# A change to a kernel

A Trainium2 kernel in Tile for eight cores. Each change is traced through the code before it is run; then its result is given, and at the end why.

## The inputs

From the reference program:

~~~python
D_MODEL = 1024
BATCH = 1
SEQ = 512
DEPTH = 1
GDN_HEADS = 8
GDN_DK = 128
GDN_DV = 128
GDN_CONV = 4
GDN_CHUNK = 64
FOX_HEADS = 8
FOX_DH = 128
FOX_BLOCK = 128
D_FF = 4 * D_MODEL
EPS = 1e-6
GDN_QK_W = GDN_HEADS * GDN_DK
GDN_V_W = GDN_HEADS * GDN_DV
FOX_W = FOX_HEADS * FOX_DH
IN_SPLITS = (GDN_QK_W, GDN_QK_W, GDN_V_W, GDN_V_W, GDN_HEADS, GDN_HEADS,
             FOX_W, FOX_W, FOX_W, FOX_HEADS, D_MODEL, D_MODEL)
N_IN = sum(IN_SPLITS)
kernel_name = "hybrid_gdn_fox_gated_merge_block"
_drawn_inputs = setup_float32
def setup_float32(seed: int = 0) -> dict:
    key = jax.random.key(0)
    ks = jax.random.split(key, 20)
    f32 = jnp.float32
    def nrm(k, shape, fan_in):
        return jax.random.normal(k, shape, f32) * (fan_in ** -0.5)
    def gain(k, shape):
        return 1.0 + 0.02 * jax.random.normal(k, shape, f32)
    dt = jnp.exp(jax.random.uniform(ks[5], (DEPTH, GDN_HEADS), f32,
                                    minval=float(np.log(1e-3)), maxval=float(np.log(1e-1))))
    return {
        "x": jax.random.normal(ks[0], (BATCH, SEQ, D_MODEL), f32),
        "norm_mix_g": gain(ks[1], (DEPTH, D_MODEL)),
        "w_in": nrm(ks[2], (DEPTH, D_MODEL, N_IN), D_MODEL),
        "gdn_conv_w": nrm(ks[3], (DEPTH, GDN_CONV, 2 * GDN_QK_W + GDN_V_W), GDN_CONV),
        "gdn_a_log": jnp.log(jax.random.uniform(ks[4], (DEPTH, GDN_HEADS), f32, minval=1.0, maxval=16.0)),
        "gdn_dt_bias": dt + jnp.log(-jnp.expm1(-dt)),
        "gdn_norm_g": gain(ks[6], (DEPTH, GDN_DV)),
        "fox_q_norm_g": gain(ks[7], (DEPTH, FOX_DH)),
        "fox_k_norm_g": gain(ks[8], (DEPTH, FOX_DH)),
        "fox_f_bias": jax.random.uniform(ks[9], (DEPTH, FOX_HEADS), f32, minval=2.0, maxval=6.0),
        "w_proj_gdn": nrm(ks[10], (DEPTH, GDN_V_W, D_MODEL), GDN_V_W),
        "w_proj_fox": nrm(ks[11], (DEPTH, FOX_W, D_MODEL), FOX_W),
        "w_out": nrm(ks[12], (DEPTH, D_MODEL, D_MODEL), D_MODEL),
        "norm_mlp_g": gain(ks[13], (DEPTH, D_MODEL)),
        "w_up": nrm(ks[14], (DEPTH, D_MODEL, D_FF), D_MODEL),
        "w_down": nrm(ks[15], (DEPTH, D_FF, D_MODEL), D_FF),
    }
def setup_float32(seed=0):
    import zlib
    import numpy as np
    out = dict(_drawn_inputs(seed))
    spreads = {}
    factors = {'norm_mix_g': 4.378,
     'gdn_norm_g': 8.0,
     'fox_q_norm_g': 8.0,
     'fox_k_norm_g': 8.0,
     'norm_mlp_g': 12.158}
    for name, (base, spread) in spreads.items():
        noise = np.random.default_rng([zlib.crc32(name.encode()), seed]).standard_normal(out[name].shape)
        drawn = base * np.exp(spread * noise) if base else spread * noise
        out[name] = __import__('jax').numpy.asarray(drawn.astype(out[name].dtype))
    for name, factor in factors.items():
        out[name] = (out[name] * factor).astype(out[name].dtype)
    return out
def setup_inputs():
    return {k: jnp.asarray(v).astype(jnp.bfloat16) for k, v in setup_float32(0).items()}
~~~

## The kernel

This version passes the check below. Parts that the changes do not touch are left out, as marked.

~~~python
import numpy as np
import ml_dtypes
import concourse.bass as bass
import concourse.tile as tile
from concourse import mybir
from concourse.libnrt import PhysicalAddress, get_dma_mask_from_physical, logical_to_physical_core_id
BF = mybir.dt.bfloat16
F32 = mybir.dt.float32
ALU = mybir.AluOpType
AF = mybir.ActivationFunctionType
AX = mybir.AxisListType
EPS = 1e-6
EIGHT = ("core_a", "core_b", "hbm")
GROUPS = [list(range(8))]
NEG = -1e30
def input_shard_spec():
    return {
        "gdn_a_log": (None, EIGHT),
        "gdn_dt_bias": (None, EIGHT),
        "fox_f_bias": (None, EIGHT),
        "w_proj_gdn": (None, None, "hbm"),
        "w_proj_fox": (None, None, "hbm"),
        "w_up": (None, None, "hbm"),
        "w_down": (None, None, "hbm"),
    }
def _consts():
    s = np.arange(128)[:, None]
    c = np.arange(128)[None, :]
    eye = np.eye(128, dtype=np.float32)
    ones = np.ones((128, 128), np.float32)
    parts = [eye, ones, np.where(s > c, NEG, 0.0), np.where(c > s, 1e30, 0.0)]
    for b in (1, 2, 4, 8, 16, 32, 64):
        parts.append(((s // (2 * b) == c // (2 * b)) & ((s // b) % 2 == 0) & ((c // b) % 2 == 1)).astype(np.float32))
    cb = np.concatenate(parts, axis=1).astype(ml_dtypes.bfloat16)
    return np.ascontiguousarray(cb)
def kernel(tc, ins, outs):
    nc = tc.nc
    V, S, P, T = nc.vector, nc.scalar, nc.gpsimd, nc.tensor
# ... lines 39 to 42 left out
    def wcols(off):
        return w_in[0, :, bass.ds(pid * 128 + off, 128)].rearrange("(k p) c -> p k c", p=128)
    with tc.sbuf_pool(name="sb", bufs=1) as pool, tc.psum_pool(name="ps", bufs=1) as pp:
        def sb(shape, dt, name, tag=None, bufs=1):
            if tag is None:
                return pool.tile(shape, dt, name=name)
            return pool.tile(shape, dt, name=name, tag=tag, bufs=bufs)
        def bank(tag, bufs):
            def f(dt=F32):
                shape = [128, 512] if dt == F32 else [128, 8, 128]
                return pp.tile(shape, dt, name="p_" + tag, tag=tag, bufs=bufs)
            return f
        class OrderedPE:
            prev = None
            on = False
            def chain(self, i):
                if self.on:
                    if self.prev is not None:
                        tc.add_manual_dep(i.ins, self.prev.name, mybir.DependencyInfo(mybir.DependencyClass.NoSync, mybir.DependencyReason.DATA), reason="pe order")
                    self.prev = i.ins
                return i
            def matmul(self, *a, **k):
                return self.chain(nc.tensor.matmul(*a, **k))
            def transpose(self, *a, **k):
                return self.chain(nc.tensor.transpose(*a, **k))
        T = OrderedPE()
        PJ, GD, FX, TN = bank("pj", 2), bank("gd", 3), bank("fx", 2), bank("tn", 1)
# ... lines 70 to 75 left out
        onef = sb([128, 128], F32, "onef")
# ... lines 77 to 104 left out
        def load_w(n, off):
            nonlocal wi
            if n != "gb":
                wt[n] = wta[:, wi]
                wi += 1
            return sy.dma_start(out=wt[n][:, :, :], in_=wcols(off))
        load_w("k", 1024)
        sy.dma_start(out=wab[:], in_=kp(w_in[0, :, 4096:4112]))
# ... lines 113 to 118 left out
        for i, n in enumerate(("gdn_dt_bias", "fox_f_bias", "gdn_a_log")):
            P.dma_start(out=hs[:, i:i + 1], in_=ins[n][0:1, 0:1].to_broadcast([128, 1]))
        P.dma_start(out=vec[16:17, :], in_=ins["fox_q_norm_g"][:, :])
        P.dma_start(out=vec[17:18, :], in_=ins["fox_k_norm_g"][:, :])
# ... lines 123 to 128 left out
        for n, off in (("fk", 5136), ("fq", 4112), ("fv", 6160), ("z", 3072), ("ga", 7192), ("gb", 8216)):
            lastw.append(load_w(n, off))
        eye = cb[:, 0:128]
        oneb = cb[:, 128:256]
        negm = cb[:, 256:384]
        negt = cb[:, 384:512]
        def lmask(i):
            return cb[:, 512 + 128 * i:640 + 128 * i]
        dstG = [sb([128, 8, 128], BF, f"dstG{i}") for i in range(2)]
        dstB = sb([128, 8, 128], BF, "dstB")
# ... lines 139 to 162 left out
        def a2a(dst, src, sem):
            inc = cc.remote_dma_broadcast_einops(dst, src, remote_sem=sem, rearrange="R p S f -> S p R f")
            cc.wait_inc(sem, inc, acquire=[dst])
        def ev(h, o, i):
            return S.activation(o, i, AF.Copy) if h else V.tensor_copy(o, i)
        with tc.collective(replica_groups=GROUPS, shared_outs=[dstG[0][:], dstG[1][:], dstB[:], dstA[:], mP[:]], sems=6) as cc:
            pw_ = FX()
# ... lines 170 to 172 left out
            def keep_warm(n):
                pw = FX()
                for i in range(n):
                    T.matmul(pw[:], zero[:, 0:128], zero[:], start=(i == 0), stop=(i == n - 1))
# ... lines 177 to 183 left out
            def sq_a(t):
                S.activation(sqj[:, 0:512], xr[:, t, 0:512], AF.Square, scale=1.0 / 32, accum_out=xs[:, 0, t:t + 1])
            def sq_v(t):
                return V.scalar_tensor_tensor(sqj2[:, 0:512], xr[:, t, 512:1024], 1.0 / 1024, xr[:, t, 512:1024], op0=ALU.mult, op1=ALU.mult, accum_out=xs[:, 1, t:t + 1])
            rxi = []
            def root(ts2):
                rxi.append(V.scalar_tensor_tensor(rx[:, ts2], xs[:, 0, ts2], EPS, xs[:, 1, ts2], op0=ALU.add, op1=ALU.add))
                return P.tensor_tensor(rx[:, ts2], rx[:, ts2], nhp[:, 0:2], op=ALU.pow)
            for t in range(4):
                sq_a(t)
# ... lines 194 to 198 left out
            def after(f):
                nonlocal behind
                with tc.issue_after(behind.ins):
                    behind = f()
            def diag(t):
                after(lambda: V.tensor_scalar(dgx[:, t, :], eye, rx[:, t:t + 1], None, op0=ALU.mult))
            diag(0)
            diag(1)
# ... lines 207 to 209 left out
            pv = TN()
            T.matmul(pv[:, 0:8], vec[0:8, :], eye[0:8, 0:8], start=True, stop=True)
            after(lambda: V.tensor_copy(mixg[:], pv[:, 0:8]))
            def turn(px_, tt, kk):
                for k2 in range(2):
                    k = 2 * kk + k2
                    for t2 in range(2):
                        T.matmul(px_[:, k2 * 256 + t2 * 128:k2 * 256 + t2 * 128 + 128], xr[:, 2 * tt + t2, k * 128:(k + 1) * 128], dgx[:, 2 * tt + t2, :], start=True, stop=True)
            def evac(px_, tt, kk):
                nonlocal last_uT
                tsl = slice(tt * 256, tt * 256 + 256)
                if kk % 2 == 0:
                    after(lambda: V.tensor_tensor(uT[:, 2 * kk:2 * kk + 2, tsl], px_[:].rearrange("p (k t) -> p k t", k=2),
                                                  mixg[:, 2 * kk:2 * kk + 2].unsqueeze(2).to_broadcast([128, 2, 256]), op=ALU.mult))
                    last_uT = behind
                else:
                    for k2 in range(2):
                        S.activation(uT[:, 2 * kk + k2, tsl], px_[:, k2 * 256:k2 * 256 + 256], AF.Copy, scale=mixg[:, 2 * kk + k2:2 * kk + k2 + 1])
            last_uT = None
            for kk in range(4):
                px_ = PJ() if kk < 2 else GD()
                turn(px_, 0, kk)
                if kk == 2:
# ... lines 233 to 236 left out
            for kk in range(4):
                px_ = (GD, FX, PJ, PJ)[kk]()
                turn(px_, 1, kk)
                evac(px_, 1, kk)
            pks = []
            def khalf(h):
                pk = FX()
                pks.append(pk)
                for k in (0, 1, 4, 5, 2, 3, 6, 7):
                    T.matmul(pk[:, 0:256], wt["k"][:, k, :], uT[:, k, 256 * h:256 * h + 256], start=(k == 0), stop=(k == 7))
# ... lines 247 to 253 left out
            def late(out, in_):
                ld = sy.dma_start(out=out, in_=in_)
                tc.add_manual_dep(ld.ins, chain[-3].ins.name, mybir.DependencyInfo(mybir.DependencyClass.Sync, mybir.DependencyReason.DATA), reason="pace")
                chain.append(ld)
# ... lines 258 to 264 left out
            def load_up(c):
                for u, roff in enumerate(sides):
                    late(wu[:, 4 * u:4 * u + 4, c * 512:(c + 1) * 512], kp(ins["w_up"][0, bass.ds(roff, 512), c * 512:(c + 1) * 512]))
# ... lines 268 to 270 left out
            def load_down(u):
                for k in range(0, 16, 4):
                    late(wd[u][:, k:k + 4, :], kp(ins["w_down"][0, bass.ds(dsides[u] + k * 128, 512), :]))
            tn0 = TN()
            pv2 = GD()[:, 0:32]
            wc = sb([128, 8, 3], BF, "wc")
            wab4 = wab[:].rearrange("p k (u h) -> p k u h", u=2)
            with tc.issue_after(last_pow.ins):
                P.tensor_copy(wc[:, :, 0:2], wab4[:, :, :, bass.ds(pg, 1)].rearrange("p k u h -> p k (u h)"))
                P.tensor_copy(wc[:, :, 2:3], wff[:, :, bass.ds(pg, 1)])
            T.matmul(pv2, vec[0:32, :], eye[0:32, 0:32], start=True, stop=True)
            vt = sb([128, 32], F32, "vt")
            V.tensor_copy(vt[:], pv2)
# ... lines 284 to 299 left out
            for i in range(4, 8):
                V.tensor_scalar(dg[:, i, :], eye, hcw[:, i:i + 1], None, op0=ALU.mult)
            with tc.issue_after(last_pow.ins):
                for i in (0, 1, 2, 3, 8, 9, 10, 11):
                    dgp = P.tensor_scalar(dg[:, i, :], eye, hcw[:, i:i + 1], None, op0=ALU.mult)
            with tc.issue_after(dgp.ins):
                xflat = xr[:].rearrange("p t d -> p (t d)")
# ... lines 307 to 310 left out
            hl_ins = {}
            def split(src, n, name):
                hl = sb([128, 2, n], BF, "hl" + name)
                V.tensor_copy(hl[:, 0, :], src)
                hl_ins[name] = V.tensor_tensor(hl[:, 1, :], src, hl[:, 0, :], op=ALU.subtract)
                return hl
            trib = sb([128, 128], BF, "trib")
            def col_bc(out, hl, t, rhs, start, stop):
                for u in range(2):
                    T.matmul(out, hl[:, u, t:t + 1].to_broadcast([128, 128]), rhs, start=(start and u == 0), stop=(stop and u == 1))
            def proj(pj, n, ks):
                for k in ks:
                    T.matmul(pj[:], wt[n][:, k, :], uT[:, k, :], start=(k == 0), stop=(k == 7))
            def proj_tok(pj, n, t):
                for k in range(8):
                    T.matmul(pj[:, t * 128:(t + 1) * 128], uT[:, k, t * 128:(t + 1) * 128], wt[n][:, k, :], start=(k == 0), stop=(k == 7))
            ch, pads, th_ins, ch_ins, pad_ins = {}, {}, {}, {}, {}
            def pad_of(n, pj, pe):
                pads[n] = sb([128, 515], BF, "pad" + n, "pad", 2)
                with tc.issue_after(ch_ins["k"].ins):
                    V.memset(pads[n][:, 0:3], 0.0)
                pad_ins[n] = ev(pe, pads[n][:, 3:515], pj[:])
            def conv(pc, ci, n, taps):
                for i in taps:
                    T.matmul(pc[:], dg[:, ci * 4 + i, :], pads[n][:, i:i + 512], start=(i == 0), stop=(i == 3))
            def silu(pc, n):
                th = sb([128, 512], BF, "th" + n, "th", 2)
                th_ins[n] = S.activation(th[:], pc[:], AF.Tanh)
                ch[n] = sb([128, 512], BF, "c" + n)
                for sl in ([slice(0, 512)] if n == "k" else [slice(0, 256), slice(256, 512)]):
                    ch_ins[n] = V.scalar_tensor_tensor(ch[n][:, sl], th[:, sl], 1.0, pc[:, sl], op0=ALU.add, op1=ALU.mult)
            def tok_sums(sq, lo):
                for t in range(4):
                    T.matmul(tn0[:, lo + t:lo + t + 1], sq[:, t * 128:(t + 1) * 128], oneb[:, 0:1], start=True, stop=True)
            def abf(ts_):
                for t in ts_:
                    for k in range(8):
                        T.matmul(tn0[:, t * 3:t * 3 + 3], uT[:, k, t * 128:(t + 1) * 128], wc[:, k, :], start=(k == 0), stop=(k == 7))
            pads["k"] = sb([128, 515], BF, "padk", "pad", 2)
            V.memset(pads["k"][:, 0:3], 0.0)
            def khalf_pad(h):
                khalf(h)
                V.tensor_copy(pads["k"][:, 3 + 256 * h:259 + 256 * h], pks[h][:, 0:256])
            abf((0, 1))
            khalf_pad(0)
            abf((2, 3))
            xx = sb([128, 2, 4], F32, "xx")
            pav = tn0[:, 0:12].rearrange("p (t u) -> p u t", u=3)
            V.tensor_scalar(xx[:, 0, :], pav[:, 0, :], hsf[:, 0:1], None, op0=ALU.add)
            V.tensor_scalar(xx[:, 1, :], pav[:, 2, :], hsf[:, 1:2], -1.0, op0=ALU.add, op1=ALU.mult)
            bb = sb([128, 4], F32, "bb")
            bb_i = V.tensor_copy(bb[:], pav[:, 1, :])
            with tc.issue_after(bb_i.ins):
                V.tensor_scalar(trib[:], negm, 0.0, None, op0=ALU.is_ge)
                V.tensor_scalar(trif[:], negm, 0.0, None, op0=ALU.is_ge)
            spx = sb([128, 2, 4], F32, "spx")
            sp_ins = S.activation(spx[:], xx[:], AF.Softplus)
            gg = sb([128, 4], F32, "gg")
            gg_i = V.tensor_scalar(gg[:], spx[:, 0, :], ea[:, 0:1], -1.0, op0=ALU.mult, op1=ALU.mult)
            hlg = split(gg[:], 4, "g")
            pre = sb([128, 8], F32, "pre")
            beta = sb([128, 4], F32, "beta")
            khalf_pad(1)
            kT = ch["k"] = sb([128, 512], BF, "ck")
            thk = sb([128, 512], BF, "thk", "th", 2)
            sqk = sb([128, 512], BF, "sqk", "sqs", 2)
            pG = tn0[:, 16:28]
            def kconv(h):
                sl = slice(256 * h, 256 * h + 256)
                pc = GD()[:, 0:256]
                for i in range(4):
                    T.matmul(pc, dg[:, 4 + i, :], pads["k"][:, 256 * h + i:256 * h + i + 256], start=(i == 0), stop=(i == 3))
                th_ins["k"] = S.activation(thk[:, sl], pc, AF.Tanh)
                ch_ins["k"] = V.scalar_tensor_tensor(kT[:, sl], thk[:, sl], 1.0, pc, op0=ALU.add, op1=ALU.mult)
            kconv(0)
            nG_after = ch_ins["k"]
            kconv(1)
            T.matmul(pG[:, 0:4], trif[:], gg[:], start=True, stop=True)
            T.matmul(pG[:, 8:12], onef[:], gg[:], start=True, stop=True)
            with tc.issue_after(ch_ins["k"].ins):
                for h in range(2):
                    sl = slice(256 * h, 256 * h + 256)
                    V.tensor_tensor(sqk[:, sl], kT[:, sl], kT[:, sl], op=ALU.mult)
            pq = PJ()
            with tc.issue_after(th_ins["k"].ins):
                S.activation(beta[:], bb[:], AF.Tanh, scale=0.5)
            with tc.issue_after(ch_ins["k"].ins):
                V.tensor_scalar(beta[:], beta[:], -0.5, -0.5, op0=ALU.mult, op1=ALU.add)
            nG = sb([128, 4], F32, "nG")
            with tc.issue_after(nG_after.ins):
                V.tensor_scalar(nG[:], pG[:, 0:4], -1.0, None, op0=ALU.mult)
            pge = FX()
            for t in range(4):
                col_bc(pge[:, t * 128:(t + 1) * 128], hlg, t, trib[:], True, False)
                T.matmul(pge[:, t * 128:(t + 1) * 128], eye, negm, start=False, stop=True)
            E = sb([128, 4, 128], BF, "E")
            for t in range(4):
                E_ins = S.activation(E[:, t, :], pge[:, t * 128:(t + 1) * 128], AF.Exp, bias=nG[:, t:t + 1])
            pkk = GD()
            for t in range(4):
                sl = slice(t * 128, (t + 1) * 128)
                T.matmul(pkk[:, sl], kT[:, sl], kT[:, sl], start=True, stop=True)
            tok_sums(sqk, 32)
            proj(pq, "q", range(0, 8))
            pv_ = PJ()
            sske = sb([128, 4], F32, "sske")
            V.tensor_scalar(sske[:], tn0[:, 32:36], EPS, None, op0=ALU.add)
            rk2 = sb([128, 4], F32, "rk2")
            V.reciprocal(rk2[:], sske[:])
            br = sb([128, 4], F32, "br")
            nbr = sb([128, 4], F32, "nbr")
            y_ins = V.tensor_tensor(nbr[:], rk2[:], beta[:], op=ALU.mult)
            irk = sb([128, 4], F32, "irk")
            Un = sb([128, 4, 128], BF, "Un")
            Ult = sb([128, 7, 4, 128], BF, "Ult", "Ult")
            Ul = [Ult[:, i] for i in range(7)]
            eye4 = eye.unsqueeze(1).to_broadcast([128, 2, 128])
            Yf = sb([128, 4, 128], BF, "Yf")
            YY = [None, None]
            XX = [None, None]
            def mask_level(eng, i, h):
                return eng.tensor_tensor(Ul[i][:, 2 * h:2 * h + 2, :], Un[:, 2 * h:2 * h + 2, :], lmask(i).unsqueeze(1).to_broadcast([128, 2, 128]), op=ALU.mult)
            def u_tile(t):
                with tc.issue_after(y_ins.ins):
                    return V.scalar_tensor_tensor(Un[:, t, :], pkk[:, t * 128:(t + 1) * 128], nbr[:, t:t + 1], E[:, t, :], op0=ALU.mult, op1=ALU.mult)
            def first(h):
                px = GD()
                for t in range(2):
                    T.matmul(px[:, t * 128:(t + 1) * 128], Ul[0][:, 2 * h + t, :], eye, start=True, stop=False)
                    T.matmul(px[:, t * 128:(t + 1) * 128], eye, eye, start=False, stop=True)
                XX[h] = sb([128, 2, 128], BF, f"X0{h}", f"X{h}", 2)
                return ev(1, XX[h][:], px[:, 0:256])
            for t in range(3):
                y_ins = u_tile(t)
            with tc.issue_after(y_ins.ins):
                y_ins = mask_level(V, 0, 0)
            y_ins = u_tile(3)
            with tc.issue_after(y_ins.ins):
                y_ins = mask_level(V, 0, 1)
            for h in range(2):
                YY[h] = sb([128, 2, 128], BF, f"Y0{h}", f"Y{h}", 2)
                with tc.issue_after(y_ins.ins):
                    y_ins = V.tensor_tensor(YY[h][:], Ul[0][:, 2 * h:2 * h + 2, :], eye4, op=ALU.add)
            proj(pv_, "v", (0,))
            first(0)
            proj(pv_, "v", (1, 2))
            x_i = first(1)
            with tc.issue_after(x_i.ins):
                pad_of("q", pq, 1)
            with tc.issue_after(y_ins.ins):
                V.tensor_scalar(br[:], nbr[:], -1.0, None, op0=ALU.mult)
            with tc.issue_after(y_ins.ins):
                mask_level(V, 1, 1)
            mk = mask_level(P, 1, 0)
            for i in range(2, 7):
                for h in range(2):
                    with tc.issue_after(mk.ins):
                        mk = mask_level(P, i, h)
                if i == 3:
                    with tc.issue_after(mk.ins):
                        mk = P.tensor_tensor(irk[:], sske[:], hp[:], op=ALU.pow)
            proj(pv_, "v", (3, 4, 5, 6, 7))
            pad_of("v", pv_, 1)
            V.memset(pre[:, 0:1], 0.0)
            V.tensor_copy(pre[:, 1:2], spx[:, 1, 0:1])
            V.tensor_tensor(pre[:, 2:3], spx[:, 1, 0:1], spx[:, 1, 1:2], op=ALU.add)
            V.tensor_tensor(pre[:, 3:4], pre[:, 2:3], spx[:, 1, 2:3], op=ALU.add)
            V.tensor_copy(pre[:, 4:8], spx[:, 1, :])
            hlp = split(pre[:], 8, "p")
            G = sb([128, 4], F32, "G")
            V.tensor_copy(G[:], pG[:, 0:4])
            eG = sb([128, 4], F32, "eG")
            S.activation(eG[:], pG[:, 0:4], AF.Exp)
            decl = sb([128, 4], F32, "decl")
            S.activation(decl[:], pG[:, 8:12], AF.Exp)
            dG = sb([128, 4], F32, "dG")
            with tc.issue_after(y_ins.ins):
                V.tensor_tensor(dG[:], pG[:, 8:12], G[:], op=ALU.subtract)
            S.activation(dG[:], dG[:], AF.Exp)
            eGb = sb([128, 512], BF, "eGb")
            brd = sb([128, 4], F32, "brd")
            V.tensor_tensor(brd[:], br[:], dG[:], op=ALU.mult)
            neG = sb([128, 4], F32, "neG")
            with tc.issue_after(y_ins.ins):
                V.tensor_scalar(neG[:], eG[:], -1.0, None, op0=ALU.mult)
            srcG = [sb([128, 8, 128], BF, f"srcG{i}") for i in range(2)]
            srcB = sb([128, 8, 128], BF, "srcB")
            srcA = sb([128, 8, 128], BF, "srcA")
            at = sb([128, 4, 128], BF, "at")
            kt = sb([128, 4, 128], BF, "kt")
            ke = sb([128, 4, 128], BF, "ke")
            vt2 = sb([128, 4, 128], BF, "vt2")
            qd = sb([128, 512], BF, "qd")
            eq = sb([128, 4], F32, "eq")
            fv = sb([128, 4, 128], BF, "fv")
            ncms = {}
            rrn = sb([128, 4], F32, "rrn")
            sz = sb([128, 4, 128], BF, "sz")
            pn_i = {}
            fx, fsq, frr, fraw = {}, {}, {}, {}
            def filler():
                qT = None
                def stats(n, lo):
                    tok_sums(fsq[n], lo)
                    ms = sb([128, 4], F32, "ms" + n)
                    V.tensor_scalar(ms[:], tn0[:, lo:lo + 4], 1.0 / 128, EPS, op0=ALU.mult, op1=ALU.add)
                    frr[n] = sb([128, 4], F32, "rr" + n)
                    holder["pow" + n] = P.tensor_tensor(frr[n][:], ms[:], nhp[:], op=ALU.pow)
                    if n == "fq":
                        nms = sb([128, 4], F32, "nms")
                        V.tensor_scalar(nms[:], ms[:], -1.0, None, op0=ALU.mult)
                        P.tensor_tensor(rrn[:], nms[:], frr[n][:], op=ALU.mult)
                def rsplit(n, mark):
                    with tc.issue_after(holder[mark].ins):
                        frr[n] = split(frr[n][:], 4, n)
                        holder["hl" + n] = hl_ins[n]
                def normed(n, mark, bank_=None):
                    pb = (bank_ or FX)()
                    for t in range(4):
                        col_bc(pb[:, t * 128:(t + 1) * 128], frr[n], t, eye, True, True)
                    fx[n] = sb([128, 512], BF, "n" + n)
                    def fin(h, mark=mark):
                        sl = slice(256 * h, 256 * h + 256)
                        with tc.issue_after(holder[mark].ins):
                            holder["nfk"] = V.tensor_tensor(fx[n][:, sl], fraw[n][:, sl], pb[:, sl], op=ALU.mult)
                    return fin
                def zproj():
                    pz = PJ()
                    for t in range(4):
                        proj_tok(pz, "z", t)
                        if t < 3:
                            yield
                    tz = sb([128, 512], BF, "tz", "th", 2)
                    S.activation(tz[:], pz[:], AF.Tanh, scale=0.5)
                    holder["z"] = (tz, pz)
                    yield
                def zgate():
                    tz, pz = holder["z"]
                    with tc.issue_after(holder["sc"].ins):
                        for h in range(2):
                            sl = slice(256 * h, 256 * h + 256)
                            V.scalar_tensor_tensor(sz[:, 2 * h:2 * h + 2, :], tz[:, sl].rearrange("p (t c) -> p t c", t=2), 1.0, pz[:, sl].rearrange("p (t c) -> p t c", t=2), op0=ALU.add, op1=ALU.mult)
                pns = {}
                def fox_a(t):
                    n = (t + 1) * 128
                    psc = FX()
                    T.matmul(psc[:, 0:n], fraw["fq"][:, t * 128:n], fx["fk"][:, 0:n], start=True, stop=False)
                    T.matmul(psc[:, t * 128:n], eye, negt, start=False, stop=True)
                    sc = sb([128, 512], F32, f"sc{t}", "sc", 2)
                    mx = sb([128, 1], F32, f"mx{t}")
                    with tc.issue_after(holder["at"].ins):
                        holder["sc"] = V.tensor_tensor_reduce(sc[:, 0:n], psc[:, 0:n], ncms[t][:, 0:n], frr["fq"][:, t:t + 1], 3e38, ALU.add, ALU.min, mx[:])
                    pr = sb([128, 512], BF, f"pr{t}", "pr", 2)
                    rs = sb([128, 1], F32, f"rs{t}")
                    S.activation(pr[:, 0:n], sc[:, 0:n], AF.Exp, bias=mx[:, 0:1], scale=-1.0, accum_out=rs[:])
                    ri = sb([128, 1], F32, f"ri{t}")
                    V.reciprocal(ri[:], rs[:])
# ... lines 568 to 570 left out
                def fox_b1(t):
                    ptp = (GD if t == 1 else PJ)(BF)
                    for j in range(t + 1):
                        T.transpose(ptp[:, j, :], pns[t][:, j * 128:(j + 1) * 128], eye)
                    pTs[t] = sb([128, 4, 128], BF, f"pT{t}", "raw", 2)
                    with tc.issue_after((holder["sc"] if t == 3 else pn_i[t]).ins):
                        holder[f"pT{t}"] = ev(0, pTs[t][:, 0:t + 1, :], ptp[:, 0:t + 1, :])
                def fox_b2(t):
                    pob = FX()
                    for j in range(t + 1):
                        T.matmul(pob[:, 0:128], fv[:, j, :], pTs[t][:, j, :], start=(j == 0), stop=(j == t))
                    S.activation(srcB[:, 2 * t:2 * t + 2, :], pob[:, 0:128].unsqueeze(1).to_broadcast([128, 2, 128]), AF.Copy)
                def convs(ci, n):
                    pc = PJ()
                    conv(pc, ci, n, (0, 1))
                    yield
                    conv(pc, ci, n, (2, 3))
                    silu(pc, n)
                    yield
                def foxproj(n):
                    pj = PJ()
                    for k in range(0, 8, 2):
                        proj(pj, n, (k, k + 1))
                        if k < 6:
                            yield
                    fraw[n] = sb([128, 512], BF, "raw" + n, "raw", 2)
                    fsq[n] = sb([128, 512], BF, "sqf" + n, "sqs", 2)
                    fi = S.activation(fsq[n][:], pj[:], AF.Square)
                    with tc.issue_after(fi.ins):
                        if n == "fq":
                            S.activation(fraw[n][:], pj[:], AF.Copy, scale=gqk[:, 0:1])
                        else:
                            S.activation(fraw[n][:], pj[:], AF.Copy)
                    yield
                pg1 = PJ()
                for t in range(4):
                    col_bc(pg1[:, t * 128:(t + 1) * 128], hlg, t, trib[:], True, True)
                S.activation(eGb[:], pg1[:], AF.Exp)
                yield
                yield from convs(2, "v")
                yield from convs(0, "q")
                qT = ch["q"]
                ptk = GD(BF)
                for t in range(4):
                    T.transpose(ptk[:, t, :], kT[:, t * 128:(t + 1) * 128], eye)
                for t in range(4):
                    T.transpose(ptk[:, 4 + t, :], ch["v"][:, t * 128:(t + 1) * 128], eye)
                yield
                def vt2_of(t):
                    with tc.issue_after(holder["amark"].ins):
                        S.activation(vt2[:, t, :], ptk[:, 4 + t, :], AF.Copy, scale=irk[:, t:t + 1])
                with tc.issue_after(holder["xm"].ins):
                    V.tensor_copy(kt[:], ptk[:, 0:4, :])
                for t in range(4):
                    ke_i = P.tensor_scalar(ke[:, t, :], kt[:, t, :], neG[:, t:t + 1], None, op0=ALU.mult)
                vt2_of(0)
                vt2_of(1)
                fk_ = foxproj("fk")
                next(fk_)
                yield
                next(fk_)
                yield
                next(fk_)
                vt2_of(2)
                vt2_of(3)
                yield
                next(fk_)
                with tc.issue_after(ke_i.ins):
                    qd_i = P.tensor_tensor(qd[:], qT[:], eGb[:], op=ALU.mult)
                yield
                fq_ = foxproj("fq")
                next(fq_)
                yield
                next(fq_)
                stats("fk", 48)
                with tc.issue_after(holder["powfk"].ins):
                    P.tensor_scalar(eye2[:], eye, 2.0, None, op0=ALU.mult)
                yield
                next(fq_)
                yield
                next(fq_)
                rsplit("fk", "mark")
                sqq = sb([128, 512], BF, "sqq", "sqs", 2)
                S.activation(sqq[:], qT[:], AF.Square)
                yield
                gz = zproj()
                next(gz)
                yield
                next(gz)
                stats("fq", 56)
                yield
                nfk = normed("fk", "vB")
                nfk(0)
                pcm = FX()
                def cum(t):
                    sl = slice(t * 128, (t + 1) * 128)
                    col_bc(pcm[:, sl], hlp[:, :, 4:8], t, trib[:], True, t == 0)
                    if t:
                        col_bc(pcm[:, sl], hlp[:, :, 0:4], t, oneb, False, True)
                cum(0)
                yield
                nfk(1, "mark")
                cum(1)
                pqk = PJ()
                for t in range(4):
                    sl = slice(t * 128, (t + 1) * 128)
                    T.matmul(pqk[:, sl], kT[:, sl], qT[:, sl], start=True, stop=True)
                tok_sums(sqq, 40)
                yield
                cum(2)
                cum(3)
                for t in (3, 2, 1, 0):
                    n = (t + 1) * 128
                    ncms[t] = sb([128, n], F32, f"ncm{t}")
                    S.activation(ncms[t][:], pcm[:, 0:n], AF.Copy, scale=rrn[:, t:t + 1])
                with tc.issue_after(holder["nfk"].ins):
                    V.tensor_scalar(eq[:], tn0[:, 40:44], EPS, EPS * 128.0, op0=ALU.add, op1=ALU.mult)
                    for h in range(2):
                        holder["at"] = V.tensor_tensor(at[:, 2 * h:2 * h + 2, :], pqk[:, 256 * h:256 * h + 256].rearrange("p (t c) -> p t c", t=2), E[:, 2 * h:2 * h + 2, :], op=ALU.mult)
                next(gz)
                yield
                fox_a(3)
                next(gz)
                out_a(0)
                out_a(1)
                yield
                pj = TN()
                proj_tok(pj, "fv", 0)
                fox_a(2)
# ... lines 700 to 735 left out
            def transposed():
                pt = TN(BF)
                for t in range(4):
                    T.transpose(pt[:, t, :], oas[t][:], eye)
                return pt
            def gate(gi, n):
                pj = PJ()
                for k in range(0, 8, 2):
                    proj(pj, n, (k, k + 1))
                    if k < 6:
                        yield
                sg = srcG[gi]
                S.activation(sg[:, 0::2, :], pj[:].rearrange("p (q t) -> p q t", q=4), AF.Tanh, scale=0.5)
                holder["srcG"] = V.tensor_copy(sg[:, 1::2, :], sg[:, 0::2, :])
                yield
# ... lines 751 to 753 left out
            def fill(n=1):
                for _ in range(n):
                    if not done and next(fill_it, done) is done:
                        done.append(1)
            for i in range(1, 7):
                Ws = []
                for h in range(2):
                    pw = GD()
                    for t in range(2):
                        T.matmul(pw[:, t * 128:(t + 1) * 128], Ul[i][:, 2 * h + t, :], XX[h][:, t, :], start=True, stop=True)
                    W = sb([128, 2, 128], BF, f"W{i}{h}", f"W{h}", 2)
                    holder["mark"] = V.tensor_tensor(W[:], pw[:, 0:256].rearrange("p (t c) -> p t c", t=2), eye4, op=ALU.add)
                    Ws.append(W)
                fill(1)
                for h in range(2):
                    W, Y = Ws[h], YY[h]
# ... lines 770 to 775 left out
                    if i < 6:
                        XX[h] = sb([128, 2, 128], BF, f"X{i}{h}", f"X{h}", 2)
                        xi = ev(h, XX[h][:], py[:, 256:512])
                        if h == 0:
                            holder["xm"] = xi
                        YY[h] = sb([128, 2, 128], BF, f"Y{i}{h}", f"Y{h}", 2)
                        holder["amark"] = ev(1, YY[h][:], py[:, 0:256])
                    else:
                        holder["Yf%d" % h] = ev(h, Yf[:, 2 * h:2 * h + 2, :], py[:, 0:256])
                fill(1)
            Y = Yf
# ... lines 787 to 789 left out
            for t in range(4):
                T.matmul(pxk[:, t * 128:(t + 1) * 128], ke[:, t, :], Y[:, t, :], start=True, stop=True)
            ev(1, nXk[:, 0:2, :], pxk[:, 0:256])
            ev(1, nXk[:, 2:4, :], pxk[:, 256:512])
            oss = sb([128, 4], F32, "oss")
            fo = sb([128, 4], F32, "fo")
            oas = {}
            pos = {}
            def out_a(t):
                po = pos[t] = GD()
                T.matmul(po[:, 0:128], at[:, t, :], vAs[t][:], start=True, stop=(t == 0))
                if t:
                    T.matmul(po[:, 0:128], qd[:, t * 128:(t + 1) * 128], Sbs[t][:], start=False, stop=True)
                osq = sb([128, 128], BF, f"osq{t}", "osq", 2)
                S.activation(osq[:], po[:, 0:128], AF.Square, scale=128 ** -0.5, accum_out=oss[:, t:t + 1])
                P.tensor_tensor(fo[:, t:t + 1], oss[:, t:t + 1], eq[:, t:t + 1], op=ALU.add)
                P.tensor_tensor(fo[:, t:t + 1], fo[:, t:t + 1], nhp[:, 0:1], op=ALU.pow)
            def out_b(t):
                oas[t] = sb([128, 128], BF, f"oa{t}")
                with tc.issue_after(pn_i[(3, 1, 1, 0)[t]].ins):
                    V.scalar_tensor_tensor(oas[t][:], pos[t][:, 0:128], fo[:, t:t + 1], sz[:, t, :], op0=ALU.mult, op1=ALU.mult)
            Sf = Sb = None
            vAs, Sbs = [], [None]
            for t in range(4):
                pv_ = GD()
                T.matmul(pv_[:, 0:128], Y[:, t, :], vt2[:, t, :], start=True, stop=(t == 0))
                if t:
                    T.matmul(pv_[:, 0:128], nXk[:, t, :], Sb[:], start=False, stop=True)
                if t < 3:
                    vB = sb([128, 128], BF, f"vB{t}", "vB", 2)
# ... lines 820 to 824 left out
                if t < 3:
# ... lines 826 to 832 left out
                    else:
                        V.scalar_tensor_tensor(nSb[:], Sf[:], decl[:, t:t + 1], pS[:, 0:128], op0=ALU.mult, op1=ALU.add)
                        holder["mark"] = V.scalar_tensor_tensor(nSf[:], Sf[:], decl[:, t:t + 1], pS[:, 0:128], op0=ALU.mult, op1=ALU.add)
                    Sf, Sb = nSf, nSb
                    Sbs.append(Sb)
# ... lines 838 to 855 left out
            tc.add_manual_dep(chain[n0].ins, holder["srcG"].ins.name, mybir.DependencyInfo(mybir.DependencyClass.Sync, mybir.DependencyReason.DATA), reason="behind the exchange")
            ph = [GD(), GD()]
            for m in range(8):
                T.matmul(ph[m // 4][:, (m % 4) * 128:(m % 4 + 1) * 128], xo[:, m * 128:(m + 1) * 128], eye2[:], start=(m % 4 == 0), stop=False, skip_group_check=True)
            hv = nc.vector.partition_id() & 1
            hoff = nc.s_assert_within(hv, 0, 1) * 4
            pst_ = sb([128, 3, 4, 128], BF, "pst_", "uT")
            mO, tb, ta = pst_[:, 0], pst_[:, 1], pst_[:, 2]
            pyb = PJ()
            for m in range(4):
                for r in range(8):
                    T.matmul(pyb[:, m * 128:(m + 1) * 128], wpb[:, r, m * 128:(m + 1) * 128], dstB[:, r, :], start=(r == 0), stop=(r == 7))
            mi = V.scalar_tensor_tensor(tb[:], dstG[1][:, bass.ds(hoff, 4), :], 1.0, pyb[:].rearrange("p (m t) -> p m t", m=4), op0=ALU.add, op1=ALU.mult)
            pya = [PJ(), FX()]
            for mh, lo, hi in ((0, 0, 2), (1, 2, 4)):
                n = hi - lo
# ... lines 872 to 874 left out
                with tc.issue_after(mi.ins):
                    V.scalar_tensor_tensor(ta[:, lo:hi, :], dstG[0][:, bass.ds(hoff + lo, n), :], 1.0, pya[mh][:, 0:n * 128].rearrange("p (m t) -> p m t", m=n), op0=ALU.add, op1=ALU.mult)
                mi = V.tensor_tensor(mO[:, lo:hi, :], ta[:, lo:hi, :], tb[:, lo:hi, :], op=ALU.add)
            p2p(lambda r: [(mP[:, 2 * i:2 * i + 2, :], mO[:, 2 * i:2 * i + 2, :], cc.sems[4 + i], mP[:, 2 * i:2 * i + 2, :]) for i in range(2)], lambda r: r ^ 1, 16)
            for rr_, src in ((0, mO), (4, mP)):
                steps = [(r, m) for r in range(2) for m in range(8)]
                steps += [(r, m) for m in range(8) for r in (2, 3)] if rr_ else [(r, m) for r in (2, 3) for m in range(8)]
                for r, m in steps:
                    o_ = ph[m // 4][:, (m % 4) * 128:(m % 4 + 1) * 128]
                    last_wo = T.matmul(o_, wo[:, rr_ + r, m * 128:(m + 1) * 128], src[:, r, :], start=False,
                                       stop=(rr_ == 4 and r == 3 and m % 4 == 3), skip_group_check=True)
                    if rr_ == 4 and r == 0 and m == 0:
                        wd[1] = sb([128, 16, 512], BF, "wd1", "wta")
# ... lines 888 to 890 left out
                        tc.add_manual_dep(chain[n0].ins, last_wo.ins.name, mybir.DependencyInfo(mybir.DependencyClass.Sync, mybir.DependencyReason.DATA), reason="behind the exchange")
            hg = sb([128, 8, 128], BF, "hg", "Ult")
            for m in range(0, 8, 2):
                V.tensor_tensor(hg[:, m:m + 2, :], ph[m // 4][:, (m % 4) * 128:(m % 4) * 128 + 256].rearrange("p (m t) -> p m t", m=2),
                                hmg[:, m:m + 2].unsqueeze(2).to_broadcast([128, 2, 128]), op=ALU.mult)
            hT = sb([128, 4, 128], BF, "hT", "sqj")
            sqh = sb([128, 8, 128], BF, "sqh", "sqj2")
# ... lines 898 to 901 left out
        with tc.collective(replica_groups=GROUPS, shared_outs=[actP[:]] + [e_[:] for e_ in every], sems=8) as cc:
            act = sb([128, 16, 128], BF, "act", "dgt")
            for c in range(4):
                pu = PJ()
                for k in range(8):
                    for m in range(4):
                        T.matmul(pu[:, m * 128:(m + 1) * 128], wu[:, k, (c * 4 + m) * 128:(c * 4 + m + 1) * 128], hg[:, k, :], start=(k == 0 and m == 0), stop=(k == 7 and m == 3), skip_group_check=True)
                ru = sb([128, 4, 128], BF, f"ru{c}", "pr", 2)
                S.activation(ru[:], pu[:], AF.Relu)
                V.tensor_tensor(act[:, c * 4:c * 4 + 4, :], ru[:], ru[:], op=ALU.mult)
                if c == 1:
                    pst = TN()
                    for m in range(8):
                        T.matmul(pst[:, 0:1], sqh[:, m, :], oneb[:, 0:1], start=(m == 0), stop=(m == 7))
                    rme = sb([128, 1], F32, "rme")
                    V.tensor_scalar(rme[:], pst[:, 0:1], 1.0 / 1024, EPS, op0=ALU.mult, op1=ALU.add)
                    r2 = sb([128, 1], F32, "r2")
                    V.reciprocal(r2[:], rme[:])
                    pht = GD(BF)
                    for m in range(4):
                        T.transpose(pht[:, m, :], hT[:, m, :], eye)
                    hf = sb([128, 512], BF, "hf", "raw", 2)
                    S.activation(hf[:], pht[:, 0:4, :].rearrange("p m t -> p (m t)"), AF.Copy)
            csl = [slice(4 * c, 4 * c + 4) for c in range(4)]
            p2p(lambda r: [(actP[:, c_, :], act[:, c_, :], cc.sems[i], actP[:, c_, :]) for i, c_ in enumerate(csl)], lambda r: r ^ 1, 16)
            part = sb([128, 512], BF, "part", "pn", 2)
            pds = [FX(), FX(), PJ(), PJ()]
            for src, w_, last in ((act, wd[0], False), (actP, wd[1], True)):
                for ks in ([range(16)] if last else [range(12), range(12, 16)]):
                    for n in range(4):
                        for k in ks:
                            T.matmul(pds[n][:, 0:128], src[:, k, :], w_[:, k, n * 128:(n + 1) * 128], start=(k == 0 and not last), stop=(k == 15 and last))
            for n in range(4):
                cs = slice(n * 128, (n + 1) * 128)
                V.scalar_tensor_tensor(part[:, cs], pds[n][:, 0:128], r2[:, 0:1], hf[:, cs], op0=ALU.mult, op1=ALU.add)
            def piece(n):
                return every[n // 2][:, :, (n % 2) * 128:(n % 2) * 128 + 128]
# ... lines 939 to 944 left out
~~~

## The check

Each version is built for the chip and then run in the instruction-level simulator with its race detector on. The run must end, and the outputs must be finite and agree with the reference within bounds. A version can fail by a data race, a semaphore race, a deadlock, NaN or inf, wrong values, a read of memory that it has not written, or a refusal by the build. The simulator fills memory that was never written with NaN and refuses most reads of bytes that still belong to an earlier tile. Tile gives a tile its slot at its first write; tiles of one tag take their slots in the order in which the code first writes them, while other ready work may be reordered; a deadlock over slots is found when the kernel is built. The race detector takes semaphore waits and drains, with what follows from them, as order. Queue order serves between TensorE's matmuls and transposes, except in the row-tile case below; on another engine it does not order a compute instruction's write after an earlier compute instruction's read, whatever the distance. It also counts as data races, when nothing orders them, two engines on one PSUM bank and 32-partition quadrant, reads included; two matmuls from different row tiles of one tiling mode into one bank and quadrant; and two Pool instructions in which different Q7 cores both read or both write the same 16 partitions, the cores being counted from each operand's start partition. A wait on an engine's compute instruction covers its earlier compute instructions. Most reads of SBUF or PSUM bytes last written under another tensor's name are refused, padding included.

## Change 1, to the kernel above

~~~diff
--- before.py
+++ after.py
@@ -368,7 +368,7 @@
             gg = sb([128, 4], F32, "gg")
             gg_i = V.tensor_scalar(gg[:], spx[:, 0, :], ea[:, 0:1], -1.0, op0=ALU.mult, op1=ALU.mult)
             hlg = split(gg[:], 4, "g")
-            pre = sb([128, 8], F32, "pre")
+            pre = sb([128, 4], F32, "pre")
             beta = sb([128, 4], F32, "beta")
             khalf_pad(1)
             kT = ch["k"] = sb([128, 512], BF, "ck")
@@ -401,16 +401,19 @@
                 V.tensor_scalar(nG[:], pG[:, 0:4], -1.0, None, op0=ALU.mult)
             pge = FX()
             for t in range(4):
-                col_bc(pge[:, t * 128:(t + 1) * 128], hlg, t, trib[:], True, False)
-                T.matmul(pge[:, t * 128:(t + 1) * 128], eye, negm, start=False, stop=True)
-            E = sb([128, 4, 128], BF, "E")
-            for t in range(4):
-                E_ins = S.activation(E[:, t, :], pge[:, t * 128:(t + 1) * 128], AF.Exp, bias=nG[:, t:t + 1])
+                col_bc(pge[:, t * 128:(t + 1) * 128], hlg, t, trib[:], True, True)
+            eGb = sb([128, 512], BF, "eGb")
+            S.activation(eGb[:], pge[:], AF.Exp)
             pkk = GD()
             for t in range(4):
                 sl = slice(t * 128, (t + 1) * 128)
                 T.matmul(pkk[:, sl], kT[:, sl], kT[:, sl], start=True, stop=True)
             tok_sums(sqk, 32)
+            for t in range(4):
+                T.matmul(pge[:, t * 128:(t + 1) * 128], eye, negm, start=False, stop=True, skip_group_check=True)
+            E = sb([128, 4, 128], BF, "E")
+            for t in range(4):
+                E_ins = S.activation(E[:, t, :], pge[:, t * 128:(t + 1) * 128], AF.Exp, bias=nG[:, t:t + 1])
             proj(pq, "q", range(0, 8))
             pv_ = PJ()
             sske = sb([128, 4], F32, "sske")
@@ -436,17 +439,17 @@
             def first(h):
                 px = GD()
                 for t in range(2):
-                    T.matmul(px[:, t * 128:(t + 1) * 128], Ul[0][:, 2 * h + t, :], eye, start=True, stop=False)
-                    T.matmul(px[:, t * 128:(t + 1) * 128], eye, eye, start=False, stop=True)
+                    T.matmul(px[:, t * 128:(t + 1) * 128], Ul[0][:, 2 * h + t, :], eye, start=True, stop=True)
                 XX[h] = sb([128, 2, 128], BF, f"X0{h}", f"X{h}", 2)
-                return ev(1, XX[h][:], px[:, 0:256])
+                with tc.issue_after(u_last.ins):
+                    return V.tensor_tensor(XX[h][:], px[:, 0:256].rearrange("p (t c) -> p t c", t=2), eye4, op=ALU.add)
             for t in range(3):
                 y_ins = u_tile(t)
             with tc.issue_after(y_ins.ins):
                 y_ins = mask_level(V, 0, 0)
             y_ins = u_tile(3)
             with tc.issue_after(y_ins.ins):
-                y_ins = mask_level(V, 0, 1)
+                u_last = y_ins = mask_level(V, 0, 1)
             for h in range(2):
                 YY[h] = sb([128, 2, 128], BF, f"Y0{h}", f"Y{h}", 2)
                 with tc.issue_after(y_ins.ins):
@@ -475,8 +478,12 @@
             V.tensor_copy(pre[:, 1:2], spx[:, 1, 0:1])
             V.tensor_tensor(pre[:, 2:3], spx[:, 1, 0:1], spx[:, 1, 1:2], op=ALU.add)
             V.tensor_tensor(pre[:, 3:4], pre[:, 2:3], spx[:, 1, 2:3], op=ALU.add)
-            V.tensor_copy(pre[:, 4:8], spx[:, 1, :])
-            hlp = split(pre[:], 8, "p")
+            T.matmul(tn0[:, 64:68], onef[:], pre[:], start=True, stop=True)
+            e0 = sb([128, 1], F32, "e0")
+            V.tensor_copy(e0[:], eye[:, 0:1])
+            run = sb([128, 4], F32, "run")
+            V.scalar_tensor_tensor(run[:], tn0[:, 64:68], e0[:, 0:1], spx[:, 1, :], op0=ALU.mult, op1=ALU.add)
+            hlp = split(run[:], 4, "p")
             G = sb([128, 4], F32, "G")
             V.tensor_copy(G[:], pG[:, 0:4])
             eG = sb([128, 4], F32, "eG")
@@ -487,7 +494,6 @@
             with tc.issue_after(y_ins.ins):
                 V.tensor_tensor(dG[:], pG[:, 8:12], G[:], op=ALU.subtract)
             S.activation(dG[:], dG[:], AF.Exp)
-            eGb = sb([128, 512], BF, "eGb")
             brd = sb([128, 4], F32, "brd")
             V.tensor_tensor(brd[:], br[:], dG[:], op=ALU.mult)
             neG = sb([128, 4], F32, "neG")
@@ -602,11 +608,6 @@
                         else:
                             S.activation(fraw[n][:], pj[:], AF.Copy)
                     yield
-                pg1 = PJ()
-                for t in range(4):
-                    col_bc(pg1[:, t * 128:(t + 1) * 128], hlg, t, trib[:], True, True)
-                S.activation(eGb[:], pg1[:], AF.Exp)
-                yield
                 yield from convs(2, "v")
                 yield from convs(0, "q")
                 qT = ch["q"]
@@ -664,9 +665,7 @@
                 pcm = FX()
                 def cum(t):
                     sl = slice(t * 128, (t + 1) * 128)
-                    col_bc(pcm[:, sl], hlp[:, :, 4:8], t, trib[:], True, t == 0)
-                    if t:
-                        col_bc(pcm[:, sl], hlp[:, :, 0:4], t, oneb, False, True)
+                    col_bc(pcm[:, sl], hlp, t, trib[:], True, True)
                 cum(0)
                 yield
                 nfk(1, "mark")
~~~

### Trace

1. The diff, in order.
 - `pre` shrinks from [128, 8] to [128, 4] F32.
 - In the `pge` bank (tag fx), four `col_bc` groups now close with stop=True. `eGb` is the Exp of `pge`. After `pkk` and `tok_sums`, four `eye`/`negm` matmuls with start=False land on the same columns, followed by `E`.
 - `first` drops its `eye`/`eye` matmul and evacuates on Vector, adding `eye4`, behind `u_last`.
 - `u_last` names the mask of half 1.
 - `pre` is summed over partitions into `tn0[:, 64:68]`. New tiles are `e0` and `run`, and `hlp` becomes a 4-wide split.
 - The old `eGb` allocation goes.
 - `pg1` (a PJ tile), its Exp and one yield leave `filler`.
 - `cum` uses a single `col_bc`.

2. `pre`: do four columns suffice? The writes are memset of 0:1, copy to 1:2, and sums to 2:3 and 3:4. All four columns are written before the matmul reads `pre[:]`, and the removed write to 4:8 was the only user of the upper half. The width closes.

3. `pge`, the first part. For each t, `col_bc(..., t, trib[:], True, True)` issues u=0 with start=True and u=1 with start=False. The tile is [128, 512] F32, which is 2048 bytes, one bank. Each output is 128 columns on all 128 partitions, so all four quadrants.
 - t=0, u=0: the bits of the bank are cleared, then those of columns 0:128 are set. u=1 adds.
 - t=1, u=0: the clear is not limited to 128:256. The Trainium skill's PSUM page states that a starting matmul clears the written bits, not the data, over the whole 2 KiB bank on the quadrants it writes. Columns 0:128 keep their sums but lose their bits. Columns 128:256 are then set, and u=1 adds.
 - t=3, u=0: everything is cleared again and 384:512 is set. u=1 adds.
 After the loop the data of all four blocks is right, and only columns 384:512 have their bits set.

4. `S.activation(eGb[:], pge[:], AF.Exp)` reads data, which bits do not affect. Its 512 columns are the cumulative log decays of each block, as `pg1` held them, and `eGb` is right. Tile orders the later matmuls into this bank after that read, because they write the same tile; the Exp and the `negm` matmuls do not collide.

5. The four late matmuls: do they add to the decays? `T.matmul(pge[:, t*128:(t+1)*128], eye, negm, start=False, stop=True, skip_group_check=True)`. Between step 3 and here, Tensor writes `pkk` (GD) and `tn0` (TN), which are other banks, and the Scalar read sets no bits. So the state is still that only 384:512 is set.
 - t=0: bits clear, hence overwrite. Columns 0:128 become `negm` alone, 0 where s <= c and -1e30 where s > c. The decay row is lost.
 - t=1 and t=2: the same.
 - t=3: bits set, so it adds, and the result is the intended sum.
 In the old order `negm` followed its own block's `col_bc` before the next start cleared the bank, so it did add. `skip_group_check=True` takes away a complaint about adding to a closed group; it does not put bits back.

6. What `E` becomes. For t=0, `AF.Exp` with `bias=nG[:, 0:1]` yields exp(0 + nG[s]) where s <= c, instead of exp(G[c] - G[s]), which is at most 1. `gg` is minus softplus times `ea`, so G falls with s and `nG` is positive and growing. Is that finite?
 `ea` presumably holds exp(`gdn_a_log`), between 1 and 16 by head (its line is left out). The input bias is the inverse softplus of a value in 1e-3 to 1e-1, about -6.9 to -2.3. The normed input has a gain near 4.378 and the weights have fan-in scale, so the projection has spread near 4.4. With bias -4.6 the softplus averages roughly 0.3 to 0.4 a token, or about 45 over 128 tokens. With `ea` of 8 that sum is some 350, and of 16 some 700. fp32 Exp overflows near 88.7, so late partitions of blocks 0 to 2 give inf on most heads. Only a head with `ea` near 1 or 2 could stay finite.

7. Where the inf goes. `u_tile(t)` computes pkk times `nbr` times `E` into `Un`, so inf appears in the upper part. `mask_level` multiplies by `lmask(i)`, which is 0 at most positions, and inf times 0 is NaN in `Ul[0]`. `first` and the Y chain carry NaN through matmuls into `Y`, the state and `oas`. The exchange then spreads one core's NaN to the others.

8. `first`: is the identity preserved? px holds Ul[0] transposed (the stationary operand is transposed and multiplied by eye), and `eye4` [128, 2, 128] is added. One input is PSUM and one SBUF, which Vector may read. `u_last` is assigned before the first call of `first`, and the edge points backwards on Vector, so no cycle appears. `x_i` is now a Vector instruction; `issue_after` then delays only the Vector memset in `pad_of("q")`, and the Scalar copy depends on pq alone. That is a matter of timing.

9. The carry. `T.matmul(tn0[:, 64:68], onef[:], pre[:])` sums `pre` over all partitions into every partition. The printed uses of `tn0` reach 0:12, 16:28, 32:36, 40:44, 48:52 and 56:60, so 64:68 is free of those. Its start clears bits in that bank, yet the groups in it printed before are complete and their data stays. Tile orders Vector reads of the bank against it. `e0` is 1 on partition 0 and 0 elsewhere, so `run` is `spx` plus the block carry on partition 0, and `trib` (s <= c) spreads that to all c. Hence `cum(t)` equals the old two-group sum. `hlp` is now [128, 2, 4], and `hl[:, u, t:t+1]` is in range for t=3. `run` is fully written before `split`.

10. `filler` loses one yield, so every later part runs one fill earlier. `xm` and `amark` are first used in the sixth fill, and both are set in the first trip of the level loop. `nfk(0)` needs `holder["vB"]` in the sixteenth fill, beyond the twelve of that loop. The lines that set `vB` and make further fills are left out, so this stays open. The PJ rotation loses one tile and gains none, which leaves no slot waiting on a later one.

11. Weighing. The carry and the `first` rewrite close. The firm fault is the overwritten decay in `pge` for t=0 to 2, independent of schedule: at best finite and wrong, and with these decay sizes Exp overflows and 0 times inf makes NaN. Wrong finite values are the lesser possibility, and a trace-time failure over `vB` is only a possibility. The forecast is inf or NaN on the way.

Verdict before the run: it produces NaN or inf (chance of passing: 3 in 100).

### Result

The version produced NaN or inf.

~~~text
concourse.bass_interp.WorkerFailure: Worker process crashed during simulation: 1 (exit code 1), 2 (exit code 1), 3 (exit code 1), 4 (exit code 1), 5 (exit code 1), 6 (exit code 1), 7 (exit code 1), 8 (exit code 1)
Worker 1 raised bass_rust.NonfiniteError: dt.float32@p_fx_446_set:[[512, 128], [1, 128]]_acted has 5460 nonfinite elements, 33.3251953125%
(The other workers' errors are in this exception's `raised`, and on stderr.)
~~~

## Trying a fix

Steps 3, 5 and 6 found it: `p_fx_446_set` is likely `pge`, and the failing read `E`'s Exp of one 128-column block. The 5460 elements equal 104*105/2: every `c >= s` on partitions 24 to 127, where `nG` alone overflows. The bits must survive all four `col_bc` groups.

~~~diff
--- before.py
+++ after.py
@@ -402,5 +402,6 @@
             pge = FX()
             for t in range(4):
-                col_bc(pge[:, t * 128:(t + 1) * 128], hlg, t, trib[:], True, True)
+                for u in range(2):
+                    T.matmul(pge[:, t * 128:(t + 1) * 128], hlg[:, u, t:t + 1].to_broadcast([128, 128]), trib[:], start=(t == 0 and u == 0), stop=(u == 1), skip_group_check=True)
             eGb = sb([128, 512], BF, "eGb")
             S.activation(eGb[:], pge[:], AF.Exp)
~~~

Only the first matmul now clears the bank. Blocks 1 to 3 find clear bits, overwrite and set them, so all 512 columns carry bits when `negm` is added. `eGb` still reads bare decays. The flag pattern is that of `pu`, with the same `skip_group_check=True`. The rewritten `run`, `cum` and `first` agree on paper, but no value past `E` has been tested; a bound or a race there is the remaining risk. Chance of passing: 85 in 100.

The patched version passed the check.

The pass confirms that the clears in `pge` were the fault, and that `run`, `cum` and `first` hold beside it, though no run tested those hunks alone; the patched version was not run on a chip. The patch cures the fault and gives up nothing of the change. "The flag pattern is that of `pu`" is true of start and `skip_group_check`; `pu` stops once for the bank, the patch once per block.

## Why change 1 failed

The deciding rule is on the Trainium skill's PSUM page: a matmul with start=True clears the written bits of the whole 2 KiB bank on its quadrants and leaves the data. Before the change, each block's `negm` came before the next start, so it still found its bits set.

On a chip the harm is real: the page measured this clearing on silicon, and the Exp overflows there by the same arithmetic. That chip run is not run.

The trace in hindsight. Step 5 decided it, resting on step 3's bit bookkeeping; step 6 carried it to overflow. One reason in step 2 is too narrow: the write to 4:8 was not the only user of the upper half of `pre`, since the old 8-wide `split` read it and `cum` used it as `hlp[:, :, 4:8]`; the diff removes those uses too, so the width still closes. The decay sizes in step 6 rested on a guess, because the line that fills `ea` is left out ("presumably"); the message confirms the overflow. Step 7's spread of NaN past `E` was not reached, since the Exp itself was refused.

Step 10 left open who sets `holder["vB"]` in time for the sixteenth fill. The failing version already reached the simulator, so a trace-time failure was ruled out by then. The patched version leaves that removed yield alone and passes, and the carry of step 9 and the rewritten `first` of step 8 pass with it.

To carry over. When a change moves a start=False matmul to after other groups have started in the same PSUM bank, list which columns still hold their written bits, because each start clears the whole bank on the quadrants it writes and the late matmul overwrites where the bit is gone. `skip_group_check=True` on such a matmul is a reason to do that count.
